# A change to a kernel

A Trainium2 kernel in Tile for eight cores. Each change is traced through the code before it is run; then its result is given, and at the end why.

## The inputs

From the reference program:

~~~python
D_MODEL = 1024
BATCH = 1
SEQ = 2048
DEPTH = 1
CHUNK = 64
N_META = 16
D_CONV = D_MODEL // 2
N_SB_HEADS = 8
SB_HEAD_DIM = 64
D_SB = N_SB_HEADS * SB_HEAD_DIM
D_MIX = D_CONV + D_SB
CONV_WIDTH = 31
Q_BLOCK = 128
D_IN_PROJ = 3 * D_CONV + 4 * D_SB
RMS_EPS = 1e-6
LN_EPS = 1e-5
kernel_name = "hymba_conformer_stickbreaking_trunk"
_drawn_inputs = setup_float32
def setup_float32(seed: int = 0) -> dict:
    key = jax.random.key(0)
    ks = jax.random.split(key, 12)
    f32 = jnp.float32
    nrm = lambda k, shape, s: jax.random.normal(k, shape, f32) * s
    return {
        "x": nrm(ks[0], (BATCH, SEQ, D_MODEL), 1.0),
        "meta_tokens": nrm(ks[1], (N_META, D_MODEL), 1.0),
        "pre_norm_g": 1.0 + nrm(ks[2], (DEPTH, D_MODEL), 0.02),
        "post_norm_g": 1.0 + nrm(ks[3], (DEPTH, D_MODEL), 0.02),
        "w_in": nrm(ks[4], (DEPTH, D_MODEL, D_IN_PROJ), D_MODEL ** -0.5),
        "conv_w": nrm(ks[5], (DEPTH, CONV_WIDTH, D_CONV), CONV_WIDTH ** -0.5),
        "conv_b": nrm(ks[6], (DEPTH, D_CONV), 0.02),
        "conv_ln_g": 1.0 + nrm(ks[7], (DEPTH, D_CONV), 0.02),
        "conv_ln_b": nrm(ks[8], (DEPTH, D_CONV), 0.02),
        "w_pw2": nrm(ks[9], (DEPTH, D_CONV, D_CONV), D_CONV ** -0.5),
        "b_pw2": nrm(ks[10], (DEPTH, D_CONV), 0.02),
        "w_out": nrm(ks[11], (DEPTH, D_MIX, D_MODEL), D_MIX ** -0.5),
    }
def setup_float32(seed=0):
    import zlib
    import numpy as np
    out = dict(_drawn_inputs(seed))
    spreads = {}
    factors = {'post_norm_g': 4.248,
     'conv_b': 3.023,
     'conv_ln_g': 4.783,
     'conv_ln_b': 5.923,
     'b_pw2': 3.341}
    for name, (base, spread) in spreads.items():
        noise = np.random.default_rng([zlib.crc32(name.encode()), seed]).standard_normal(out[name].shape)
        drawn = base * np.exp(spread * noise) if base else spread * noise
        out[name] = __import__('jax').numpy.asarray(drawn.astype(out[name].dtype))
    for name, factor in factors.items():
        out[name] = (out[name] * factor).astype(out[name].dtype)
    return out
def setup_inputs():
    return {k: jnp.asarray(v).astype(jnp.bfloat16) for k, v in setup_float32(0).items()}
~~~

## The kernel

This version passes the check below. Lines that stand in the diff are not repeated here, as marked.

~~~python
import ml_dtypes
import numpy as np
import concourse.bass as bass
from concourse import mybir
DT = mybir.dt
ALU = mybir.AluOpType
AF = mybir.ActivationFunctionType
BF = DT.bfloat16
F32 = DT.float32
GROUPS = [list(range(8))]
NB = 16
A_BLKS = 8
B_BLKS = 7
KPAD = 128
def input_shard_spec():
    return {}
def _bf(a):
    return np.asarray(a, dtype=np.float32).astype(ml_dtypes.bfloat16)
def _consts():
    ident = np.eye(128, dtype=np.float32)
    q = np.arange(128)[:, None]
    k = np.arange(128)[None, :]
    neg = np.where(k < q, 0.0, -30000.0).astype(np.float32)
    m32 = (np.arange(128)[:, None] % 32 == np.arange(32)[None, :]).astype(np.float32)
    ones = np.full((128, 128), 1.0 / 512.0, np.float32)
    cst = np.concatenate([ident, neg, m32, ones], axis=1)
    sel = np.zeros((8, 76, 76), np.float32)
    for r in range(8):
        sel[r] = np.eye(76)
        if r == 0:
            sel[r, 0:30, 0:30] = 0
            for j in range(16):
                sel[r, 60 + j, 14 + j] = 1.0
    return _bf(cst), _bf(sel.reshape(8 * 76, 76))
def kernel(tc, ins, outs):
    nc = tc.nc
    out = outs[0]
    out2 = out[0]
    x = ins["x"][0]
    w_in = ins["w_in"][0]
    cst_np, sel_np = _consts()
    cst_d = nc.inline_tensor(cst_np, name="cst_tab")
    sel_d = nc.inline_tensor(sel_np, name="sel_tab")
    pid = nc.sync.partition_id()
    pidp = nc.gpsimd.partition_id()
    from contextlib import ExitStack
    es = ExitStack()
# ... lines 48 to 56 stand in the diff
    def after(d, first):
        tc.add_manual_dep(d.ins, first.ins.name, mybir.DependencyInfo(mybir.DependencyClass.Sync, mybir.DependencyReason.DATA), reason="dma order")
    warm = t1([1, 8], F32, "warm")
    nc.vector.memset(warm[:], 0.0)
    nc.scalar.activation(out=warm[:], in_=warm[:], func=AF.Sigmoid)
    xo = t1([128, 2, 1024], BF, "xo")
    hm = t1([76, 1024], BF, "hm", "T3")
    xv = x.rearrange("(b r p) d -> p r b d", b=2, r=8, p=128)
    nc.sync.dma_start(out=xo[:, 0, :], in_=xv[:, bass.ds(pid, 1), 0, :].rearrange("p r d -> p (r d)"))
    nc.sync.dma_start(out=xo[:, 1, :], in_=xv[:, bass.ds(pid, 1), 1, :].rearrange("p r d -> p (r d)"))
    nc.sync.dma_start(out=hm[0:30, :], in_=x[bass.ds((pid * 128 + 2018) % 2048, 30), :])
    nc.sync.dma_start(out=hm[30:60, :], in_=x[bass.ds(pid * 128 + 994, 30), :])
    cst = t1([128, 416], BF, "cst")
    nc.scalar.dma_start(out=cst[:], in_=cst_d[:, :])
    ident = cst[:, 0:128]
    negm = cst[:, 128:256]
    m32 = cst[:, 256:288]
    ones = cst[:, 288:416]
    vrow = t1([24, 128], BF, "vrow")
    nc.scalar.dma_start(out=vrow[0:8, :], in_=ins["pre_norm_g"][0].rearrange("(a p) -> a p", p=128))
    nc.scalar.dma_start(out=hm[60:76, :], in_=ins["meta_tokens"][:, :])
    sel = t1([76, 76], BF, "sel")
    nc.sync.dma_start(out=sel[:], in_=sel_d[bass.ds(pid * 76, 76), :])
    for j, nm in enumerate(("conv_b", "conv_ln_g", "conv_ln_b", "b_pw2")):
        nc.gpsimd.dma_start(out=vrow[8 + 4 * j:12 + 4 * j, :], in_=ins[nm][0].rearrange("(a p) -> a p", p=128))
    wnat = t1([31, 512], BF, "wnat")
    nc.gpsimd.dma_start(out=wnat[:], in_=ins["conv_w"][0])
    wglu = t1([128, 8, 1536], BF, "wglu", "G")
    wv_ = w_in.rearrange("(k p) n -> p k n", p=128)
    wqkvg = t1([128, 8, 256], BF, "wqkvg")
    for j in range(4):
        nc.sync.dma_start(out=wqkvg[:, :, 64 * j:64 * j + 64], in_=wv_[:, :, bass.ds(pid * 64 + 1536 + 512 * j, 64)])
    nc.sync.dma_start(out=wglu[:, :, 512:1024], in_=wv_[:, :, 512:1024])
    wpw2 = t1([128, 4, 512], BF, "wpw2")
    pgb = t1([128, 1024], BF, "pgb")
    xr = t1([128, 2, 1024], BF, "xr")
    def late_loads(first):
        after(nc.sync.dma_start(out=wglu[:, :, 1024:1536], in_=wv_[:, :, 1024:1536]), first)
        after(nc.sync.dma_start(out=wpw2[:], in_=ins["w_pw2"][0].rearrange("(k p) n -> p k n", p=128)), first)
        after(nc.sync.dma_start(out=pgb[:], in_=ins["post_norm_g"][0:1, :].to_broadcast([128, 1024])), first)
        for b in range(B_BLKS):
# ... lines 98 to 108 stand in the diff
    rs = t1([128, 3], F32, "rs")
# ... lines 110 to 127 stand in the diff
        for b in range(2):
            pt = PT.tile([128, 8, 128], BF, name="pt", tag="pt")
            for k in range(8):
                nc.tensor.transpose(pt[:, k, :], un[:, b, 128 * k:128 * k + 128], ident)
            lo, hi = (0, 8) if b == 0 else (0, 4)
            nc.vector.tensor_tensor(out=uT[:, b, lo:hi, :], in0=pt[:, lo:hi, :], in1=g8[:, lo:hi].unsqueeze(2).to_broadcast([128, hi - lo, 128]), op=ALU.mult)
            for k in range(hi, 8):
                uT_done = nc.scalar.activation(out=uT[:, b, k, :], in_=pt[:, k, :], func=AF.Copy, scale=g8[:, k:k + 1])
            inc = cc.remote_dma_broadcast_einops(uall[b][:], uT[:, b, :, :].rearrange("p k t -> p (k t)"), remote_sem=cc.sems[b], repeat="R p f -> S p R f")
        for b in range(2):
# ... lines 138 to 159 stand in the diff
            nc.tensor.matmul(pg[:, :, 30:158], w, uT[:, :, k, :], start=False, stop=(k == 7), skip_group_check=True)
        return pg
    def glu_b():
        for cb in range(4):
            pg = glu_mm(512, cb)
            nc.scalar.activation(out=sgb[:, cb, :, :], in_=pg[:], func=AF.Sigmoid)
    def glu_a():
        for cb in range(4):
            pg = glu_mm(0, cb)
            last = nc.vector.tensor_tensor(out=xs[:, cb, :, 0:158], in0=pg[:], in1=sgb[:, cb, :, :], op=ALU.mult)
            yield
# ... lines 171 to 186 stand in the diff
    for r in range(4):
        nc.vector.tensor_copy(wsel[32 * r:32 * r + 32, :, :], wps[32 * r:32 * r + 32, :, :].rearrange("p g (d f) -> p g d f", f=4)[:, :, :, r])
# ... lines 189 to 216 stand in the diff
            if i == 1:
                yield
        nc.scalar.copy(vv[:, 1 + 4 * j:5 + 4 * j, :], pv[:, :, 0:64])
        sg = W2.tile([128, 4, 64], F32, name="sg")
        nc.scalar.activation(out=sg[:], in_=pv[:, :, 64:128], func=AF.Sigmoid)
        nc.vector.tensor_tensor(out=gs[:, 4 * j:4 * j + 4, :], in0=pv[:, :, 64:128], in1=sg[:], op=ALU.mult)
        yield
    NA = 3
# ... lines 225 to 235 stand in the diff
    so_done = {}
    rA = t1([128, 4, 128], BF, "rA")
    rB = t1([128, 4, B_BLKS * 16], BF, "rB")
    rC = t1([128, 4, 128], BF, "rC")
    def chunks(i):
        n = i + 1
        res = []
        while n > 0:
            if n > 4:
                c = 4
            elif n == 4:
                c = 2
            else:
                c = n
# ... lines 250 to 310 stand in the diff
            inc = cc.remote_dma_broadcast_einops(dst, src, remote_sem=recv, rearrange=rearrange, repeat=repeat, sizes=sizes)
            cc.wait_inc(recv, inc, acquire=[dst])
    cT = t1([128, 2, 4, 128], BF, "cT")
    call = t1([128, 8, 512], BF, "call", "WD")
# ... lines 315 to 321 stand in the diff
                                     X[:, g, 320 * cb:320 * cb + 320].rearrange("p (s t) -> p s t", s=2)[:, :, 4 * d:4 * d + 128], start=(d == 0), stop=(d == 7),
                                     tile_position=(0, 32 * g), skip_group_check=True)
# ... lines 324 to 336 stand in the diff
            nc.vector.scalar_tensor_tensor(out=vj[:], in0=mu2[:, 1, 128 * sg_:128 * sg_ + 128], scalar=0.0, in1=ident, op0=ALU.max, op1=ALU.mult, accum_out=vd[:, sg_:sg_ + 1])
# ... lines 338 to 356 stand in the diff
            nc.scalar.activation(out=sl[:, cb, :], in_=yn2[:, cb, :], func=AF.Sigmoid, scale=lng[:, cb:cb + 1], bias=lnb[:, cb:cb + 1])
            nc.vector.tensor_scalar(out=lin[:, cb, :], in0=yn2[:, cb, :], scalar1=lng[:, cb:cb + 1], scalar2=lnb[:, cb:cb + 1], op0=ALU.mult, op1=ALU.add)
        cs = t1([128, 4, 256], BF, "cs")
# ... lines 360 to 366 stand in the diff
            yield
        exch(call[:], cT[:, 1, :, :].rearrange("p c t -> p (c t)"), "c", repeat="R p f -> S p R f")
        yield
# ... lines 370 to 376 stand in the diff
            nc.scalar.activation(out=sg[:], in_=pg[:], func=AF.Sigmoid)
            nc.vector.tensor_tensor(out=gate[:, cb, :, :], in0=pg[:], in1=sg[:], op=ALU.mult)
            yield
        nc.sync.dma_start(out=woc, in_=ins["w_out"][0, 0:512, :].rearrange("(k p) n -> p k n", p=128))
        wosv = ins["w_out"][0, 512:1024, :].rearrange("(h q l) n -> h l q n", h=8, q=4, l=16)
# ... lines 382 to 412 stand in the diff
    yBall_ = t1([128, B_BLKS, 1024], BF, "yBall_", "uall1")
    yAall = yAall_[:]
# ... lines 415 to 460 stand in the diff
~~~

## The check

Each version is built for the chip and then run in the instruction-level simulator with its race detector on. The run must end, and the outputs must be finite and agree with the reference within bounds. A version can fail by a data race, a semaphore race, a deadlock, NaN or inf, wrong values, a read of memory that it has not written, or a refusal by the build. The simulator fills memory that was never written with NaN and refuses most reads of bytes that still belong to an earlier tile. Tile gives a tile its slot at its first write; tiles of one tag take their slots in the order in which the code first writes them, while other ready work may be reordered; a deadlock over slots is found when the kernel is built. The race detector takes semaphore waits and drains, with what follows from them, as order. Queue order serves between TensorE's matmuls and transposes, except in the row-tile case below; on another engine it does not order a compute instruction's write after an earlier compute instruction's read, whatever the distance. It also counts as data races, when nothing orders them, two engines on one PSUM bank and 32-partition quadrant, reads included; two matmuls from different row tiles of one tiling mode into one bank and quadrant; and two Pool instructions in which different Q7 cores both read or both write the same 16 partitions, the cores being counted from each operand's start partition. A wait on an engine's compute instruction covers its earlier compute instructions. Most reads of SBUF or PSUM bytes last written under another tensor's name are refused, padding included.

## Change 1, to the kernel above

~~~diff
--- before.py
+++ after.py
@@ -48,9 +48,11 @@
     P1 = es.enter_context(tc.tile_pool(name="const", bufs=1))
     W3 = es.enter_context(tc.tile_pool(name="work", bufs=3))
     W2 = es.enter_context(tc.tile_pool(name="work2", bufs=2))
-    PZ = es.enter_context(tc.tile_pool(name="pz", bufs=4, space=bass.MemoryType.PSUM))
+    PZ = es.enter_context(tc.tile_pool(name="pz", bufs=2, space=bass.MemoryType.PSUM))
     PT = es.enter_context(tc.tile_pool(name="pt", bufs=2, space=bass.MemoryType.PSUM))
     PO = es.enter_context(tc.tile_pool(name="po", bufs=2, space=bass.MemoryType.PSUM))
+    ET = mybir.EngineType
+    es.enter_context(tc.manual_schedule(engines={ET.PE, ET.Activation, ET.DVE}))
     es.enter_context(nc.allow_non_contiguous_dma(reason="small strided loads"))
     def t1(shape, dt, name, tag=None):
         return P1.tile(shape, dt, name=name, tag=tag or name)
@@ -98,11 +100,11 @@
             after(nc.sync.dma_start(out=xr[16 * b:16 * b + 16, 0, :], in_=x[bass.ds(pid * 16 + 128 * (A_BLKS + b), 16), :]), first)
         after(nc.sync.dma_start(out=xr[:, 1, :], in_=x[128 * 15:2048, :]), first)
     vec = t1([128, 24], F32, "vec")
-    g8 = vec[:, 0:8]
+    g8 = t1([128, 8], F32, "g8")
     convb, lng, lnb, bpw = (vec[:, 8 + 4 * j:12 + 4 * j] for j in range(4))
-    vps = PZ.tile([128, 8], BF, name="vps", tag="z")
+    vps = PZ.tile([128, 8], BF, name="vps", tag="m")
     nc.tensor.transpose(vps[:, :], vrow[0:8, :], ident[0:8, 0:8])
-    nc.scalar.copy(g8, vps[:])
+    nc.scalar.activation(out=g8[:], in_=vps[:], func=AF.Copy, scale=32.0)
     mhalf = t1([128, 4], F32, "mhalf")
     nc.gpsimd.memset(mhalf[:], -0.5)
     ss = t1([128, 3], F32, "ss")
@@ -110,18 +112,20 @@
     un = t1([128, 2, 1024], BF, "un", "T1")
     junkh = t1([128, 1024], BF, "junkh", "T5")
     def rstd(c, m):
-        nc.vector.tensor_scalar(out=rs[0:m, c:c + 1], in0=ss[0:m, c:c + 1], scalar1=1.0 / 1024, scalar2=1e-6, op0=ALU.mult, op1=ALU.add)
-        nc.gpsimd.tensor_tensor(out=rs[0:m, c:c + 1], in0=rs[0:m, c:c + 1], in1=mhalf[0:m, 0:1], op=ALU.pow)
+        nc.vector.tensor_scalar(out=rs[0:m, c:c + 1], in0=ss[0:m, c:c + 1], scalar1=1024e-6, scalar2=None, op0=ALU.add)
+        return nc.gpsimd.tensor_tensor(out=rs[0:m, c:c + 1], in0=rs[0:m, c:c + 1], in1=mhalf[0:m, 0:1], op=ALU.pow)
+    uh = t1([76, 1024], BF, "uh", "T4")
     nc.scalar.activation(out=un[:, 0, :], in_=xo[:, 0, :], func=AF.Square, accum_out=ss[:, 0:1])
     rstd(0, 128)
     nc.vector.scalar_tensor_tensor(out=un[:, 1, :], in0=xo[:, 1, :], scalar=1.0, in1=xo[:, 1, :], op0=ALU.mult, op1=ALU.mult, accum_out=ss[:, 1:2])
     rstd(1, 128)
     nc.scalar.activation(out=junkh[0:76, :], in_=hm[:], func=AF.Square, accum_out=ss[0:76, 2:3])
-    rstd(2, 76)
-    for b in range(2):
-        nc.vector.tensor_scalar(out=un[:, b, :], in0=xo[:, b, :], scalar1=rs[:, b:b + 1], scalar2=None, op0=ALU.mult)
-    uh = t1([76, 1024], BF, "uh", "T4")
+    nc.vector.tensor_scalar(out=un[:, 0, :], in0=xo[:, 0, :], scalar1=rs[:, 0:1], scalar2=None, op0=ALU.mult)
+    rs_done = rstd(2, 76)
+    nc.vector.tensor_scalar(out=un[:, 1, :], in0=xo[:, 1, :], scalar1=rs[:, 1:2], scalar2=None, op0=ALU.mult)
     nc.vector.tensor_scalar(out=uh[:], in0=hm[:], scalar1=rs[0:76, 2:3], scalar2=None, op0=ALU.mult)
+    def late_pool(inst):
+        after(inst, rs_done)
     uT = t1([128, 2, 8, 128], BF, "uT")
     uall = [t1([128, 8, 1024], BF, f"uall{b}") for b in range(2)]
     with tc.collective(replica_groups=GROUPS, shared_outs=[uall[0][:], uall[1][:]], sems=2, stream="u") as cc:
@@ -138,22 +142,22 @@
             cc.wait_inc(cc.sems[b], inc, acquire=[uall[b][:]])
     after(nc.sync.dma_start(out=wglu[:, :, 0:512], in_=wv_[:, :, 0:512]), uT_done)
     uav = [uall[b][:].rearrange("p r (k t) -> p r k t", k=8) for b in range(2)]
-    ph = PZ.tile([128, 8, 60], F32, name="ph", tag="z")
-    pm = PZ.tile([128, 8, 16], F32, name="pm", tag="z")
+    ph = PZ.tile([128, 8, 60], F32, name="ph", tag="m")
+    pm = PZ.tile([128, 8, 16], F32, name="pm", tag="m")
     for k in range(8):
         nc.tensor.matmul(ph[:, k, :], uh[:, 128 * k:128 * k + 128], sel[:, 0:60], start=True, stop=True)
         nc.tensor.matmul(pm[:, k, :], uh[:, 128 * k:128 * k + 128], sel[:, 60:76], start=True, stop=True)
     uhT = t1([128, 8, 60], BF, "uhT")
-    nc.vector.tensor_tensor(out=uhT[:], in0=ph[:], in1=g8.unsqueeze(2).to_broadcast([128, 8, 60]), op=ALU.mult)
+    nc.vector.tensor_tensor(out=uhT[:], in0=ph[:], in1=g8[:].unsqueeze(2).to_broadcast([128, 8, 60]), op=ALU.mult)
     umT = t1([128, 8, 128], BF, "umT")
-    nc.gpsimd.memset(umT[:], 0.0)
-    nc.vector.tensor_tensor(out=umT[:, :, 112:128], in0=pm[:], in1=g8.unsqueeze(2).to_broadcast([128, 8, 16]), op=ALU.mult)
+    late_pool(nc.gpsimd.memset(umT[:], 0.0))
+    nc.vector.tensor_tensor(out=umT[:, :, 112:128], in0=pm[:], in1=g8[:].unsqueeze(2).to_broadcast([128, 8, 16]), op=ALU.mult)
     xs = t1([128, 4, 2, 160], BF, "xs")
-    nc.gpsimd.memset(xs[:, :, :, 158:160], 0.0)
+    late_pool(nc.gpsimd.memset(xs[:, :, :, 158:160], 0.0))
     sgb = t1([128, 4, 2, 158], BF, "sgb")
     X = t1([128, 4, 1280], BF, "X", "X")
     def glu_mm(half, cb):
-        pg = PZ.tile([128, 2, 158], F32, name="pg", tag="z")
+        pg = PZ.tile([128, 2, 158], F32, name="pg", tag="m")
         for k in range(8):
             w = wglu[:, k, half + 128 * cb: half + 128 * cb + 128]
             nc.tensor.matmul(pg[:, :, 0:30], w, uhT[:, k, :].rearrange("p (s t) -> p s t", s=2), start=(k == 0), stop=(k == 7), skip_group_check=True)
@@ -171,16 +175,14 @@
         xf = xs[:].rearrange("p c s t -> p (c s t)")
         for r in range(4):
             for g in range(4):
-                nc.sync.dma_start(out=X[32 * r:32 * r + 32, g, 0:1276], in_=xf[32 * g:32 * g + 32, r:r + 1276])
+                q = nc.sync if r < 2 else nc.scalar
+                q.dma_start(out=X[32 * r:32 * r + 32, g, 0:1276], in_=xf[32 * g:32 * g + 32, r:r + 1276])
         late_loads(last)
         yield
     glu_b()
-    vps2 = PZ.tile([128, 24], BF, name="vps2", tag="z")
-    nc.tensor.transpose(vps2[:, :], vrow[:], ident[0:24, 0:24])
-    nc.scalar.copy(vec[:, 8:24], vps2[:, 8:24])
     wrep = t1([31, 16, 4, 32], BF, "wrep", "T2")
-    nc.gpsimd.tensor_copy(wrep[:], wnat[:].rearrange("p (g c) -> p g c", c=32).unsqueeze(2).to_broadcast([31, 16, 4, 32]))
-    wps = PZ.tile([128, 16, 32], F32, name="wps", tag="z")
+    late_pool(nc.gpsimd.tensor_copy(wrep[:], wnat[:].rearrange("p (g c) -> p g c", c=32).unsqueeze(2).to_broadcast([31, 16, 4, 32])))
+    wps = PZ.tile([128, 16, 32], F32, name="wps", tag="m")
     for g in range(16):
         nc.tensor.matmul(wps[:, g, :], wrep[:, g, :, :].rearrange("p f c -> p (f c)"), ident[0:31, 0:32], start=True, stop=True)
     wsel = t1([128, 16, 8], BF, "wsel")
@@ -189,28 +191,33 @@
     WD = t1([128, 128, 32], BF, "WD", "WD")
     nc.gpsimd.tensor_tensor(out=WD[:], in0=wsel[:].rearrange("p g d -> p (g d)").unsqueeze(2).to_broadcast([128, 128, 32]),
                             in1=m32.unsqueeze(1).to_broadcast([128, 128, 32]), op=ALU.mult)
+    vps2 = PZ.tile([128, 24], BF, name="vps2", tag="m")
+    nc.tensor.transpose(vps2[:, :], vrow[:], ident[0:24, 0:24])
+    nc.scalar.copy(vec[:, 8:24], vps2[:, 8:24])
     qk = t1([128, 2048], BF, "qk")
     kT = t1([128, KPAD + 2048], BF, "kT")
     after(nc.gpsimd.memset(kT[64:128, :], 0.0), uT_done)
     vv = t1([128, 17, 64], BF, "vv")
     gs = t1([128, 16, 64], BF, "gs")
-    pkm = PZ.tile([128, 16], F32, name="pkm", tag="z")
+    pkm = PZ.tile([128, 16], F32, name="pkm", tag="m")
     for k in range(8):
         nc.tensor.matmul(pkm[0:64, :], wqkvg[:, k, 64:128], umT[:, k, 112:128], start=(k == 0), stop=(k == 7))
     nc.vector.tensor_copy(kT[0:64, 112:128], pkm[0:64, :])
-    pvm = PZ.tile([128, 64], F32, name="pvm", tag="z")
+    pvm = PZ.tile([128, 64], F32, name="pvm", tag="m")
     for k in range(8):
         nc.tensor.matmul(pvm[:], umT[:, k, :], wqkvg[:, k, 128:192], start=(k == 0), stop=(k == 7))
     nc.vector.tensor_copy(vv[:, 0, :], pvm[:])
     def proj(j):
         b, r0 = j // 2, 4 * (j % 2)
-        pq = PZ.tile([128, 512], F32, name="pq", tag="z")
+        pq = PZ.tile([128, 512], F32, name="pq", tag="m")
         for k in range(8):
             nc.tensor.matmul(pq[:], wqkvg[:, k, 0:128], uav[b][:, r0:r0 + 4, k, :], start=(k == 0), stop=(k == 7))
+            if k == 3:
+                yield
         nc.vector.tensor_copy(kT[0:64, KPAD + 512 * j:KPAD + 512 * j + 512], pq[64:128, :])
         nc.scalar.copy(qk[:, 512 * j:512 * j + 512], pq[:])
         yield
-        pv = PZ.tile([128, 4, 128], F32, name="pv", tag="z")
+        pv = PZ.tile([128, 4, 128], F32, name="pv", tag="m")
         for i in range(4):
             for k in range(8):
                 nc.tensor.matmul(pv[:, i, :], uav[b][:, r0 + i, k, :], wqkvg[:, k, 128:256], start=(k == 0), stop=(k == 7))
@@ -225,11 +232,11 @@
     abufs = []
     for i in range(NA):
         ab = t1([128, KPAD + 2048], BF, f"ab{i}")
-        nc.gpsimd.memset(ab[:, 0:112], 0.0)
+        late_pool(nc.gpsimd.memset(ab[:, 0:112], 0.0))
         abufs.append(ab)
     PB = [t1([128, 2072], F32, f"PB{i}") for i in range(2)]
     for pb_ in PB:
-        nc.gpsimd.memset(pb_[:, 2064:2065], 1.0)
+        late_pool(nc.gpsimd.memset(pb_[:, 2064:2065], 1.0))
     sA = t1([64, 8, 128], BF, "sA")
     sB = t1([64, 8, B_BLKS * 16], BF, "sB")
     sC = t1([16, 4, 128], BF, "sC")
@@ -250,61 +257,73 @@
             res.append(c)
             n -= c
         return res
-    def attn(i):
-        ab = abufs[i % NA]
-        o = PO.tile([128, 64], F32, name="o", tag="o")
+    class Chunk:
+        pass
+    seq = []
+    for i in range(NB):
         hi = KPAD + 128 * (i + 1)
-        Pb = PB[i % 2]
-        base = hi - 2064
-        top = True
         cl = chunks(i)
-        nmm = i + 2
         done = 0
         for ci, n in enumerate(cl):
-            last = ci == len(cl) - 1
-            lo_b = hi - 128 * n
-            lo = lo_b - 16 if last else lo_b
-            w = hi - lo
-            z = PZ.tile([128, 512], F32, name="z", tag="z")
-            nc.tensor.matmul(z[:, 0:w], qk[:, 128 * i:128 * i + 128], kT[:, lo:hi], start=True, stop=not top, skip_group_check=True)
-            if top:
-                nc.tensor.matmul(z[:, w - 128:w], ident, negm, start=False, stop=True, skip_group_check=True)
-            s = W3.tile([128, 512], F32, name="s")
-            nc.scalar.activation(out=s[:, 0:w], in_=z[:, 0:w], func=AF.Sigmoid, scale=-0.125)
-            a0, a1 = lo - base, hi - base
-            nc.vector.tensor_tensor_scan(out=Pb[:, a0:a1][:, ::-1], data0=s[:, 0:w][:, ::-1], data1=s[:, 0:w][:, ::-1],
-                                         initial=(1.0 if top else Pb[:, a1:a1 + 1]), op0=ALU.mult, op1=ALU.bypass)
-            nc.gpsimd.tensor_tensor(out=ab[:, lo:hi], in0=Pb[:, a0 + 1:a1 + 1], in1=Pb[:, a0:a1], op=ALU.subtract)
-            b0 = lo_b // 128 - (1 if last else 0)
-            nb = n + (1 if last else 0)
-            pt = PT.tile([128, 8, 128], BF, name="pt", tag="pt")
-            for j in range(nb):
-                nc.tensor.transpose(pt[:, j, :], ab[:, 128 * (b0 + j):128 * (b0 + j) + 128], ident)
-            aT = W3.tile([128, 5, 128], BF, name="aT")
-            nc.scalar.copy(aT[:, 0:nb, :], pt[:, 0:nb, :])
-            for j in range(nb):
-                nc.tensor.matmul(o[:], aT[:, j, :], vv[:, b0 + j, :], start=(done == 0), stop=(done == nmm - 1))
-                done += 1
-            hi = lo_b
-            top = False
-            if not last:
-                yield
-        sg = W2.tile([128, 64], BF, name="so")
-        so_done[i] = nc.vector.tensor_tensor(out=sg[:], in0=o[:], in1=gs[:, i, :], op=ALU.mult)
+            c = Chunk()
+            c.i, c.first, c.last, c.hi = i, ci == 0, ci == len(cl) - 1, hi
+            c.lo_b = hi - 128 * n
+            c.lo = c.lo_b - 16 if c.last else c.lo_b
+            c.w = c.hi - c.lo
+            c.base = KPAD + 128 * (i + 1) - 2064
+            c.b0 = c.lo_b // 128 - (1 if c.last else 0)
+            c.nb = n + (1 if c.last else 0)
+            c.j0, done = done, done + c.nb
+            seq.append(c)
+            hi = c.lo_b
+    oblk = {}
+    def st_z(c):
+        z = PZ.tile([128, 512], F32, name="z", tag="z")
+        nc.tensor.matmul(z[:, 0:c.w], qk[:, 128 * c.i:128 * c.i + 128], kT[:, c.lo:c.hi], start=True, stop=not c.first, skip_group_check=True)
+        if c.first:
+            nc.tensor.matmul(z[:, c.w - 128:c.w], ident, negm, start=False, stop=True, skip_group_check=True)
+        c.s = W3.tile([128, 512], F32, name="s")
+        nc.scalar.activation(out=c.s[:, 0:c.w], in_=z[:, 0:c.w], func=AF.Sigmoid, scale=-0.125)
+    def st_scan(c):
+        ab, Pb = abufs[c.i % NA], PB[c.i % 2]
+        a0, a1 = c.lo - c.base, c.hi - c.base
+        s = c.s
+        nc.vector.tensor_tensor_scan(out=Pb[:, a0:a1][:, ::-1], data0=s[:, 0:c.w][:, ::-1], data1=s[:, 0:c.w][:, ::-1],
+                                     initial=(1.0 if c.first else Pb[:, a1:a1 + 1]), op0=ALU.mult, op1=ALU.bypass)
+        nc.gpsimd.tensor_tensor(out=ab[:, c.lo:c.hi], in0=Pb[:, a0 + 1:a1 + 1], in1=Pb[:, a0:a1], op=ALU.subtract)
+    def st_T(c):
+        ab = abufs[c.i % NA]
+        pt = PT.tile([128, 8, 128], BF, name="pt", tag="pt")
+        for j in range(c.nb):
+            nc.tensor.transpose(pt[:, j, :], ab[:, 128 * (c.b0 + j):128 * (c.b0 + j) + 128], ident)
+        c.aT = W3.tile([128, 5, 128], BF, name="aT")
+        nc.scalar.copy(c.aT[:, 0:c.nb, :], pt[:, 0:c.nb, :])
+    def st_av(c):
+        if c.first:
+            oblk[c.i] = PO.tile([128, 512], F32, name="ob", tag="o")
+        o = oblk[c.i][:, 0:64]
+        for j in range(c.nb):
+            nc.tensor.matmul(o, c.aT[:, j, :], vv[:, c.b0 + j, :], start=(c.j0 + j == 0), stop=(c.last and j == c.nb - 1))
+    def st_so(c):
+        i = c.i
+        c.so = W2.tile([128, 64], BF, name="so")
+        so_done[i] = nc.vector.tensor_tensor(out=c.so[:], in0=oblk[i][:, 0:64], in1=gs[:, i, :], op=ALU.mult)
+    def st_ps(c):
+        i = c.i
+        obt = oblk[i][:].bitcast(BF)
         if i < 15:
-            ps = PO.tile([64, 128], BF, name="ps", tag="o")
-            nc.tensor.transpose(ps[:], sg[:], ident)
+            ps = obt[0:64, 128:256]
+            nc.tensor.transpose(ps, c.so[:], ident)
             if i < A_BLKS:
-                nc.scalar.copy(sA[:, i, :], ps[:])
+                nc.scalar.copy(sA[:, i, :], ps)
             else:
                 b = i - A_BLKS
-                nc.scalar.copy(sB[:, :, 16 * b:16 * b + 16], ps[:].rearrange("d (s t) -> d s t", t=16))
+                nc.scalar.copy(sB[:, :, 16 * b:16 * b + 16], ps.rearrange("d (s t) -> d s t", t=16))
         else:
-            ps = PO.tile([16, 4, 128], BF, name="ps", tag="o")
+            ps = obt[0:16, 128:640].rearrange("l (q t) -> l q t", q=4)
             for q in range(4):
-                nc.tensor.transpose(ps[:, q, :], sg[:, 16 * q:16 * q + 16], ident)
-            nc.vector.tensor_copy(sC[:], ps[:])
-        yield
+                nc.tensor.transpose(ps[:, q, :], c.so[:, 16 * q:16 * q + 16], ident)
+            nc.vector.tensor_copy(sC[:], ps)
     def exch(dst, src, stream, rearrange=None, repeat=None, sizes=None):
         with tc.collective(replica_groups=GROUPS, shared_outs=[dst], sems=1, stream=stream) as cc:
             (recv,) = cc.sems
@@ -315,7 +334,7 @@
     def conv_path():
         yy = t1([128, 4, 2, 256], BF, "yy", "T1")
         for cb in range(4):
-            pc = PZ.tile([128, 2, 128], F32, name="pc", tag="z")
+            pc = PZ.tile([128, 2, 128], F32, name="pc", tag="m")
             for d in range(8):
                 for g in range(4):
                     nc.tensor.matmul(pc[32 * g:32 * g + 32, :, :], WD[:, (cb * 4 + g) * 8 + d, :],
@@ -324,13 +343,13 @@
             nc.scalar.activation(out=yy[:, cb, 0, :], in_=pc[:].rearrange("p s t -> p (s t)"), func=AF.Identity, bias=convb[:, cb:cb + 1])
             nc.scalar.activation(out=yy[:, cb, 1, :], in_=pc[:].rearrange("p s t -> p (s t)"), func=AF.Square, bias=convb[:, cb:cb + 1])
             yield
-        pst = PZ.tile([128, 2, 256], F32, name="pst", tag="z")
+        pst = PZ.tile([128, 2, 256], F32, name="pst", tag="m")
         for cb in range(4):
             nc.tensor.matmul(pst[:].rearrange("p a t -> p (a t)"), ones, yy[:, cb, :, :].rearrange("p a t -> p (a t)"), start=(cb == 0), stop=(cb == 3))
+        yield
         mu2 = t1([128, 2, 256], F32, "mu2")
         nc.scalar.activation(out=mu2[:, 0, :], in_=pst[:, 0, :], func=AF.Square)
         nc.vector.tensor_tensor(out=mu2[:, 1, :], in0=pst[:, 1, :], in1=mu2[:, 0, :], op=ALU.subtract)
-        yield
         vd = t1([128, 2], F32, "vd")
         vj = t1([128, 128], BF, "vj")
         for sg_ in range(2):
@@ -338,19 +357,22 @@
         vr = t1([128, 2], F32, "vr")
         nc.vector.tensor_scalar(out=vr[:], in0=vd[:], scalar1=1e-5, scalar2=None, op0=ALU.add)
         nc.gpsimd.tensor_tensor(out=vr[:], in0=vr[:], in1=mhalf[:, 0:2], op=ALU.pow)
+        yield
         nc.vector.tensor_scalar(out=vr[:], in0=vr[:], scalar1=512.0, scalar2=None, op0=ALU.mult)
         dd = t1([128, 2, 2, 128], BF, "dd")
         for sg_ in range(2):
             nc.vector.tensor_scalar(out=dd[:, 0, sg_, :], in0=ident, scalar1=vr[:, sg_:sg_ + 1], scalar2=None, op0=ALU.mult)
             nc.vector.scalar_tensor_tensor(out=dd[:, 1, sg_, :], in0=ident, scalar=vr[:, sg_:sg_ + 1], in1=dd[:, 0, sg_, :], op0=ALU.mult, op1=ALU.subtract)
-        prl = PZ.tile([128, 256], F32, name="prl", tag="z")
+        prl = PZ.tile([128, 256], F32, name="prl", tag="m")
         for h in range(2):
             nc.tensor.matmul(prl[:], ones, dd[:, h, :, :].rearrange("p s t -> p (s t)"), start=(h == 0), stop=(h == 1))
         yield
         yn = t1([128, 4, 256], F32, "yn", "T2")
         nc.vector.tensor_tensor(out=yn[:], in0=yy[:, :, 0, :], in1=pst[:, 0, :].unsqueeze(1).to_broadcast([128, 4, 256]), op=ALU.subtract)
+        yield
         yn2 = t1([128, 4, 256], BF, "yn2", "T3")
         nc.vector.tensor_tensor(out=yn2[:], in0=yn[:], in1=prl[:].unsqueeze(1).to_broadcast([128, 4, 256]), op=ALU.mult)
+        yield
         sl = t1([128, 4, 256], BF, "sl", "T4")
         lin = t1([128, 4, 256], BF, "lin", "T5")
         for cb in range(4):
@@ -360,7 +382,7 @@
         nc.vector.tensor_tensor(out=cs[:], in0=lin[:], in1=sl[:], op=ALU.mult)
         yield
         for co in range(4):
-            pp = PZ.tile([128, 2, 128], F32, name="pp", tag="z")
+            pp = PZ.tile([128, 2, 128], F32, name="pp", tag="m")
             for k in range(4):
                 nc.tensor.matmul(pp[:], wpw2[:, k, 128 * co:128 * co + 128], cs[:, k, :], start=(k == 0), stop=(k == 3))
             nc.vector.scalar_tensor_tensor(out=cT[:, :, co, :], in0=pp[:], scalar=bpw[:, co:co + 1], in1=gate[:, co, :, :], op0=ALU.add, op1=ALU.mult)
@@ -370,7 +392,7 @@
     gate = t1([128, 4, 2, 128], BF, "gate")
     def gate_path():
         for cb in range(4):
-            pg = PZ.tile([128, 2, 128], F32, name="pgt", tag="z")
+            pg = PZ.tile([128, 2, 128], F32, name="pgt", tag="m")
             for k in range(8):
                 nc.tensor.matmul(pg[:], wglu[:, k, 1024 + 128 * cb:1024 + 128 * cb + 128], uT[:, :, k, :], start=(k == 0), stop=(k == 7))
             sg = W2.tile([128, 2, 128], F32, name="sgt")
@@ -382,31 +404,36 @@
         for h in range(8):
             nc.sync.dma_start(out=wos[16 * h:16 * h + 16, :, :], in_=wosv[h])
         yield
-    def outproj(m, cl, rs_, xres, y, start_after):
-        pz = [PZ.tile([128, 512], F32, name="po", tag="z") for _ in range(2)]
+    def outproj(m, cl, rs_, xres, y, res):
+        pz = [PZ.tile([128, 512], F32, name="po", tag="m") for _ in range(2)]
         for k in range(4):
             for h in range(2):
-                mm = nc.tensor.matmul(pz[h][0:m, :], cl(k), woc[:, k, 512 * h:512 * h + 512], start=(k == 0), stop=False)
-                if k == 0:
-                    after(mm, start_after)
-        for k in range(4):
-            for h in range(2):
+                nc.tensor.matmul(pz[h][0:m, :], cl(k), woc[:, k, 512 * h:512 * h + 512], start=(k == 0), stop=False)
+            if k == 1:
+                yield
+        yield
+        for h in range(2):
+            for k in range(4):
                 nc.tensor.matmul(pz[h][0:m, :], rs_[:, k, :], wos[:, k, 512 * h:512 * h + 512], start=False, stop=(k == 3))
+            if h == 0 and y is yA:
+                yield
         sq = W2.tile([128, 2], F32, name="sq")
         tt = W2.tile([128, 1024], BF, name="tt")
         for h in range(2):
             nc.scalar.activation(out=tt[0:m, 512 * h:512 * h + 512], in_=pz[h][0:m, :], func=AF.Square, accum_out=sq[0:m, h:h + 1])
-        r = W2.tile([128, 2], F32, name="rr")
-        nc.vector.tensor_tensor(out=r[0:m, 0:1], in0=sq[0:m, 0:1], in1=sq[0:m, 1:2], op=ALU.add)
-        nc.vector.tensor_scalar(out=r[0:m, 1:2], in0=r[0:m, 0:1], scalar1=1.0 / 1024, scalar2=1e-6, op0=ALU.mult, op1=ALU.add)
-        nc.gpsimd.tensor_tensor(out=r[0:m, 1:2], in0=r[0:m, 1:2], in1=mhalf[0:m, 0:1], op=ALU.pow)
+        r = W2.tile([128, 1], F32, name="rr")
+        nc.vector.tensor_scalar(out=r[0:m, :], in0=sq[0:m, 0:1], scalar1=sq[0:m, 1:2], scalar2=1024e-6, op0=ALU.add, op1=ALU.add)
+        nc.gpsimd.tensor_tensor(out=r[0:m, :], in0=r[0:m, :], in1=mhalf[0:m, 0:1], op=ALU.pow)
+        if y is yA:
+            yield
         y = tt if y is None else y
-        nc.vector.scalar_tensor_tensor(out=tt[0:m, 0:512], in0=pz[0][0:m, :], scalar=r[0:m, 1:2], in1=pgb[0:m, 0:512], op0=ALU.mult, op1=ALU.mult)
-        nc.scalar.activation(out=tt[0:m, 512:1024], in_=pz[1][0:m, :], func=AF.Copy, scale=r[0:m, 1:2])
-        nc.vector.tensor_tensor(out=y[:, 0:512], in0=tt[0:m, 0:512], in1=xres[:, 0:512], op=ALU.add)
+        nc.scalar.activation(out=tt[0:m, 512:1024], in_=pz[1][0:m, :], func=AF.Copy, scale=r[0:m, 0:1])
+        nc.vector.scalar_tensor_tensor(out=tt[0:m, 0:512], in0=pz[0][0:m, :], scalar=r[0:m, 0:1], in1=pgb[0:m, 0:512], op0=ALU.mult, op1=ALU.mult)
+        nc.vector.tensor_tensor(out=y[0:m, 0:512], in0=tt[0:m, 0:512], in1=xres[:, 0:512], op=ALU.add)
         nc.vector.tensor_tensor(out=tt[0:m, 512:1024], in0=tt[0:m, 512:1024], in1=pgb[0:m, 512:1024], op=ALU.mult)
-        nc.vector.tensor_tensor(out=y[:, 512:1024], in0=tt[0:m, 512:1024], in1=xres[:, 512:1024], op=ALU.add)
-        return y
+        nc.vector.tensor_tensor(out=y[0:m, 512:1024], in0=tt[0:m, 512:1024], in1=xres[:, 512:1024], op=ALU.add)
+        res.append(y)
+        yield
     yA = t1([128, 1024], BF, "yA")
     yB = t1([B_BLKS * 16, 1024], BF, "yB")
     yAall_ = t1([128, 8, 1024], BF, "yAall_", "uall0")
@@ -415,46 +442,84 @@
     yBall = yBall_[:]
     cB = t1([128, 4, B_BLKS, 16], BF, "cB")
     callv = call[:].rearrange("p r (c t) -> p r c t", c=4)
+    wo = t1([128, 8, 1024], BF, "wo", "G")
+    woc, wos = wo[:, 0:4, :], wo[:, 4:8, :]
     def drain(g):
         for _ in g:
             pass
-    def out_a():
-        outproj(128, lambda k: cT[:, 0, k, :], rA[:], xo[:, 0, :], yA[:], so_done[7])
+    def copy_c():
+        nc.gpsimd.tensor_copy(cB[:], callv[:, 0:B_BLKS, :, bass.ds(pidp * 16, 16)].rearrange("p b c t -> p c b t"))
+        nc.vector.tensor_scalar(out=pgb[:], in0=pgb[:], scalar1=32.0, scalar2=None, op0=ALU.mult)
+        yield
+    def send_a():
+        exch(rA[:], sA[:].rearrange("d s t -> d (s t)"), "s", rearrange="R (q l) (S f) -> S (R l) q f", sizes={"q": 4, "l": 16})
+        yield
+    def send_b():
+        exch(rB[:], sB[:].rearrange("d s t -> d (s t)"), "s", rearrange="R (q l) (S f) -> S (R l) q f", sizes={"q": 4, "l": 16})
+        yield
+    def send_c():
+        exch(rC[:].rearrange("p q t -> p (q t)"), sC[:].rearrange("l q t -> l (q t)"), "s", repeat="R l f -> S (R l) f")
+        yield
+    def send_ya():
         exch(yAall, yA[:], "y", repeat="R p f -> S p R f")
         nc.sync.dma_start(out=out2[0:1024, :].rearrange("(r p) d -> p r d", p=128), in_=yAall)
         yield
-    def copy_c():
-        nc.gpsimd.tensor_copy(cB[:], callv[:, 0:B_BLKS, :, bass.ds(pidp * 16, 16)].rearrange("p b c t -> p c b t"))
-        yield
-    wo = t1([128, 8, 1024], BF, "wo", "G")
-    woc, wos = wo[:, 0:4, :], wo[:, 4:8, :]
-    pr = [proj(j) for j in range(4)]
-    fill = [pr[1], glu_a(), pr[2], gate_path(), pr[3], conv_path(), copy_c(), out_a()]
-    def step():
-        while fill:
-            try:
-                next(fill[0])
-                return
-            except StopIteration:
-                fill.pop(0)
-    drain(pr[0])
-    for i in range(NB):
-        if i in (4, 8, 12):
-            drain(pr[i // 4])
-        if i == 15:
-            while fill:
-                step()
-        for _ in attn(i):
-            if i < 15:
-                step()
-        if i == 7:
-            exch(rA[:], sA[:].rearrange("d s t -> d (s t)"), "s", rearrange="R (q l) (S f) -> S (R l) q f", sizes={"q": 4, "l": 16})
-        if i == 14:
-            exch(rB[:], sB[:].rearrange("d s t -> d (s t)"), "s", rearrange="R (q l) (S f) -> S (R l) q f", sizes={"q": 4, "l": 16})
-            outproj(B_BLKS * 16, lambda k: cB[:, k, :, :].rearrange("p b t -> p (b t)"), rB[:], xr[0:B_BLKS * 16, 0, :], yB[:], so_done[14])
-            exch(yBall, yB[:], "y", repeat="R (b t) f -> S (R t) b f", sizes={"b": B_BLKS, "t": 16})
-            nc.sync.dma_start(out=out2[1024:1024 + 128 * B_BLKS, :].rearrange("(b p) d -> p b d", p=128), in_=yBall)
-    exch(rC[:].rearrange("p q t -> p (q t)"), sC[:].rearrange("l q t -> l (q t)"), "s", repeat="R l f -> S (R l) f")
-    yC = outproj(128, lambda k: callv[:, 7, k, :], rC[:], xr[:, 1, :], None, so_done[15])
-    nc.sync.dma_start(out=out2[1920:2048, :], in_=yC[:])
+    def send_yb():
+        exch(yBall, yB[:], "y", repeat="R (b t) f -> S (R t) b f", sizes={"b": B_BLKS, "t": 16})
+        nc.sync.dma_start(out=out2[1024:1024 + 128 * B_BLKS, :].rearrange("(b p) d -> p b d", p=128), in_=yBall)
+        yield
+    resC = []
+    P = [proj(j) for j in range(4)]
+    GA, GT, CV = glu_a(), gate_path(), conv_path()
+    OA = outproj(128, lambda k: cT[:, 0, k, :], rA[:], xo[:, 0, :], yA, [])
+    OB = outproj(B_BLKS * 16, lambda k: cB[:, k, :, :].rearrange("p b t -> p (b t)"), rB[:], xr[0:B_BLKS * 16, 0, :], yB, [])
+    OC = outproj(128, lambda k: callv[:, 7, k, :], rC[:], xr[:, 1, :], None, resC)
+    CC, SA, SB, SC, SYA, SYB = copy_c(), send_a(), send_b(), send_c(), send_ya(), send_yb()
+    plan = {}
+    def put(t0, g, n):
+        for k in range(n):
+            plan.setdefault(t0 + k, []).append(g)
+    put(0, P[1], 4)
+    put(4, GA, 5)
+    put(8, P[2], 4)
+    put(12, CV, 11)
+    put(17, P[3], 4)
+    put(21, GT, 5)
+    put(18, SA, 1)
+    put(25, CV, 5)
+    put(32, CC, 1)
+    put(32, OA, 5)
+    put(37, SYA, 1)
+    put(43, SB, 1)
+    put(44, OB, 2)
+    put(46, OB, 1)
+    put(47, SYB, 1)
+    put(48, SC, 1)
+    put(49, OC, 3)
+    LT = 2
+    LA = 3
+    drain(P[0])
+    nch = len(seq)
+    for t in range(nch + LA + 4):
+        if t < nch:
+            st_z(seq[t])
+        if 0 <= t - LA < nch:
+            st_av(seq[t - LA])
+        p = t - LA - 1
+        if 0 <= p < nch and seq[p].last:
+            st_ps(seq[p])
+        for g in plan.pop(t, ()):
+            next(g, None)
+        if t < nch:
+            st_scan(seq[t])
+        if 0 <= t - LA < nch and seq[t - LA].last:
+            st_so(seq[t - LA])
+        if 0 <= t - LT < nch:
+            st_T(seq[t - LT])
+    for t in sorted(plan):
+        for g in plan[t]:
+            next(g, None)
+    for g in [*P, GA, GT, CV, CC, OA, OB, OC, SA, SB, SC, SYA, SYB]:
+        assert next(g, None) is None
+    nc.sync.dma_start(out=out2[1920:2048, :], in_=resC[0][:])
     es.close()
~~~

### Trace

1. Hunks in order.
- Pools: PZ goes from 4 to 2 slots; `manual_schedule(engines={ET.PE, ET.Activation, ET.DVE})` is entered.
- Norms: `g8` is its own tile scaled by 32; `rstd` drops the 1/1024; Pool setup is tied to `rs_done`.
- Tags: non-attention PSUM tiles move from "z" to "m" (vps, ph, pm, pg, wps, vps2, pkm, pvm, pq, pv, pc, pst, prl, pp, pgt, po).
- X copies are split over two queues; `vps2` moves after WD.
- `proj` gains a yield at `k == 3`.
- `attn` becomes the stages st_z, st_scan, st_T, st_av, st_so and st_ps; `ps` shares the bank of `ob`.
- `conv_path` has its yields moved and added.
- `outproj` becomes a generator; `pgb` is scaled by 32 in `copy_c`.
- The fill list becomes `plan`, indexed by t.

2. PSUM space. PZ has two tags with 2 slots each, one bank per slot: 4 banks. PT has 2 and PO has 2. The total is 8 banks, which the Trainium skill's PSUM page gives as the whole of PSUM. It fits exactly, and it leaves "m" with two live tiles at most.

3. Scaling. `rstd` now gives (ss + 1024e-6)^-0.5, which is the old value divided by 32. `scale=32.0` on g8 restores it in uT, uhT and umT. In `outproj` the same factor is restored by `pgb` times 32 in `copy_c`. `put(32, CC, 1)` precedes `put(32, OA, 5)`, and the pgb multiply by 32 is traced before all three outproj calls. Values agree.

4. `ob` sharing. Accumulation uses fp32 columns 0:64, bytes 0 to 255. `obt[0:64, 128:256]` is bytes 256 to 511; the i = 15 case `128:640` ends at byte 1279, inside 2048. The transpose may clear the bank's bits, but `st_ps` runs after the last av matmul of that block and after `st_so`, on which it depends through `c.so`. The partial sum is finished, so nothing is lost.

5. Chunk count. Blocks 0 to 2 give 1 chunk each, 3 to 6 give 2, 7 to 10 give 3, 11 to 14 give 4, and block 15 (n = 16: 4, 4, 4, 2, 2) gives 5. That is 3 + 8 + 12 + 16 + 5 = 44. Block 7 is chunks 11 to 13, so its `st_ps` comes at t = 17, and `put(18, SA, 1)` follows it. Block 14 ends at chunk 38, with `st_ps` at 42 and SB at 43. Block 15 ends at 43, with `st_ps` at 47 and SC at 48. The sends follow their sources.

6. Projections against use. Block 4 starts at chunk 5, with P[1] done at t = 3. Block 8 starts at chunk 14, with P[2] done at 11. Block 12 starts at chunk 27, with P[3] done at 20. Each write of kT, qk and vv is traced first.

7. Early "m" tiles. ph and pm take the two slots and are read by the uhT and umT multiplies before glu_b's pg. In each glu step a pg is read before the next but one is written. pq at t = 0 to 1 is read by two copies; pv follows. GA's t = 8 trip issues only DMAs, so P[2] starting at 8 meets no extra live tile. No more than two are live here.

8. conv_path on the clock, from `put(12, CV, 11)`. t = 12 to 15 write pc for cb 0 to 3. t = 16 writes pst and yields. t = 17 does mu2, vd, vr and the pow, then yields. t = 18 does the multiply by 512, dd and the prl matmuls, then yields. t = 19 does yn, which reads `pst[:, 0, :]`. t = 20 does yn2, which reads prl. So pst is live from t = 16 to yn at t = 19.

9. What else takes "m" in that window? `put(17, P[3], 4)` starts proj(3) at t = 17, after CV in that list because CV was put first. Its first trip issues pq with k = 0 to 3 and stops at the new `if k == 3: yield`. The pc tiles are already read by their Activation instructions. Slots now: one holds pst, the other holds pq, half accumulated.

10. t = 18, with the list order CV, P[3], SA. CV issues `prl = PZ.tile([128, 256], F32, name="prl", tag="m")` and its first matmul. This is a third live "m" tile with two slots. Which slot can free?
- pq: its readers are `nc.vector.tensor_copy(kT[0:64, ...], pq[64:128, :])` and `nc.scalar.copy(qk[...], pq[:])`. Both need the k = 7 matmul, which P[3] issues at t = 18, after prl on PE.
- pst: its last reader is yn, on DVE at t = 19.

11. Can yn run ahead and free pst? Its data are ready: yy and pst only, with no use of prl. In the code's DVE order, though, the entries after dd are the kT copy from pq (P[3], t = 18), then st_scan(18), and then yn. The kT copy waits for pq's k = 7 matmul; that matmul stands behind prl on PE; prl waits for a slot. The slot of pst waits for yn, and yn stands behind the kT copy. The cycle is closed: prl → yn → kT copy → pq matmul 7 → prl.

12. Does the order of those queues hold? A free scheduler could issue pq's k = 4 to 7 first, or pull yn forward, and the cycle would open. The new `manual_schedule` names exactly PE, Activation and DVE, and the hand-laid stage order below it only makes sense if the traced order is kept there. Its body is not printed, and the Trainium skill does not say; this is the one assumption. All the instructions of the cycle are on PE and DVE, both in that set.

13. Recheck of the counts. The yields before prl are four in the cb loop, one after pst and one after the pow; the seventh trip, t = 12 + 6 = 18, issues prl. P[3]'s first trip is at 17, its second at 18, after CV. Before the change there were four slots and free ordering, and `fill` ran `pr[3]` to its end before `conv_path()`, so these three tiles did not meet in the traced order.

14. Remaining places. OA takes five trips at 32 to 36, OB three at 44 to 46, OC three at 49 to 51, each matching its yields, and the closing `assert next(g, None) is None` holds. CV's 15 yields are used by 11 + 5 trips. Two po tiles per outproj fit the two slots, since GT ends at 25 and CV's last pp is at 27.

15. Weighing. Values, bank space, send order and `ob` sharing close. The slot cycle at t = 18 is certain on every schedule that keeps PE and DVE in traced order, and slot deadlocks are found at build, before any simulated access. The forecast is a deadlock over tag "m", met when prl wants a slot while pst and the half-done pq hold both.

Verdict before the run: it deadlocks (chance of passing: 7 in 100).

### Result

The version deadlocked.

~~~text
concourse.bass_interp.DeadlockException: Deadlock detected!
Tile wo_386 (needed by I-1358, InstDMACopy from kernel.py::402) is waiting for a slot of tag 'G' of pool 'const' (bufs=1); all of that tag's slots are held by wglu_140.
Tile prl_1112 (needed by I-1113, InstMatmult from kernel.py::368) is waiting for a slot of tag 'm' of pool 'pz' (bufs=2); all of that tag's slots are held by pq_1084, pst_1046.
If the tiles on a line above must be live at the same time, raise bufs= for their tag or give some of them another tag.
Core 0, ins I-1114, InstMatmult from kernel.py::368 deadlocked waiting for instruction I-1113, InstMatmult from kernel.py::368 to start in instruction I-1114
Core 0, ins I-1115, InstMatmult from kernel.py::214 deadlocked waiting for instruction I-1114, InstMatmult from kernel.py::368 to start in instruction I-1115
Core 0, ins I-1116, InstMatmult from kernel.py::214 deadlocked waiting for instruction I-1115, InstMatmult from kernel.py::214 to start in instruction I-1116
Core 0, ins I-1117, InstMatmult from kernel.py::214 deadlocked waiting for instruction I-1116, InstMatmult from kernel.py::214 to start in instruction I-1117
Core 0, ins I-1119, InstTensorCopy from kernel.py::217 deadlocked waiting for instruction I-1118, InstMatmult from kernel.py::214 to complete in instruction I-1119
Core 0, ins I-1120, InstTensorCopy from kernel.py::218 deadlocked waiting for instruction I-1118, InstMatmult from kernel.py::214 to complete in instruction I-1120
Core 0, ins I-1120, InstTensorCopy from kernel.py::218 deadlocked waiting for instruction I-1119, InstTensorCopy from kernel.py::217 to complete in instruction I-1120
Core 0, ins I-1126, InstTensorScalarPtr from kernel.py::291 deadlocked waiting for instruction I-1119, InstTensorCopy from kernel.py::217 to start in instruction I-1126
Core 0, ins I-1127, InstTensorTensor from kernel.py::293 deadlocked waiting for instruction I-11
~~~

## Trying a fix

Steps 9 to 12 found it: prl_1112 (I-1113) wants a slot of tag 'm' while pst_1046 and the half-done pq_1084 hold both, started by `put(17, P[3], 4)`. The repair must start that pq only after yn; the plan line alone supplies this and keeps bufs=2.

~~~diff
--- before.py
+++ after.py
@@ -484,5 +484,5 @@
     put(8, P[2], 4)
     put(12, CV, 11)
-    put(17, P[3], 4)
+    put(19, P[3], 4)
     put(21, GT, 5)
     put(18, SA, 1)
~~~

At t = 18 only pst and prl hold "m". At t = 19 yn is traced before pq, so pst frees without waiting for pq. P[3] ends at 22, before block 12 at 27. The new risk is the overlap at 21 and 22: pv stays half done while pgt and pp take turns in the other slot, but each is read on DVE before the next is written. The wo line should follow wglu's release. A hidden race remains possible. Chance of passing: 77 in 100.

The patched version passed the check.

The pass confirms that moving `put(17, P[3], 4)` to 19 opens the cycle and that the `wo` wait was no second fault; the patched version was not run on a chip. It cures the fault and gives up only P[3]'s trips beside CV at t = 17 and 18. "The repair must start that pq only after yn" is too strong: issuing `pq`'s k = 4 to 7 ahead of `prl` also opens the cycle.

## Why change 1 failed

The rule, from the message: while all slots of a tag are held, the next tile waits, and with PE and DVE in traced order that wait also holds what is traced behind it on its own engine, and whatever depends on that. A slot must be freed by work that stands ahead of the waiting tile, or does not depend on it. Before the change there were four slots and no `manual_schedule`, and `fill` finished `pr[3]` before `conv_path()` began, so no half-done `pq` stood beside `pst` and `prl` in the traced order.

On a chip. The build stops while the instructions are being ordered, so no program exists and nothing reaches a chip.

The trace in hindsight. Steps 8 to 11 decided it, and they hold. Step 12 rested on a guess about the unprinted body of `manual_schedule`; the message settles it, since DVE and PE instructions wait for earlier ones of their own engine to start. The printed message breaks off before it reaches yn; that yn stands behind the kT copy is read from the code, and the patch that passed bears it out. Recounted and right: 44 chunks, eight banks, `prl` on the seventh trip at t = 18, last `pp` at t = 27. The patched version leaves these counts alone; P[3] now ends at t = 22, still ahead of block 12 at 27.

To carry over. When engines are kept in traced order, list the live tiles of each tag against its slots at each planned trip, half-accumulated ones at a yield included. Where a tile has to wait for a slot, follow the work that frees it, with all that stands ahead of that work on its queue: none of it may depend on the waiting tile or on an instruction held behind it.
